# A change to a kernel

A Trainium2 kernel in Tile. Each change is traced through the code before it is run; then its result is given, and at the end why.

## The inputs

From the reference program:

~~~python
D_MODEL = 1024
BATCH = 1
SEQ = 2048
DEPTH = 2
GRID_W = 64
CTX_LEN = 256
N_MIXERS = 2
RMS_EPS = 1e-6
RW_HEAD = 64
RW_WIDTH = D_MODEL
RW_HEADS = RW_WIDTH // RW_HEAD
W_LORA = 64
A_LORA = 64
RW_IN_COLS = 4 * RW_WIDTH + 2 * (W_LORA + A_LORA)
RW_MIX_COLS = 3 * RW_WIDTH + 2 * (W_LORA + A_LORA)
GN_EPS = 64e-5
DA_HEADS = 8
DA_HEAD = 64
DA_VHEAD = 2 * DA_HEAD
DA_QW = DA_HEADS * 2 * DA_HEAD
DA_VW = DA_HEADS * DA_VHEAD
DA_GW = DA_VW
DA_IN_COLS = 2 * DA_QW + DA_VW + DA_GW
SUBLN_EPS = 1e-5
ROPE_THETA = 10000.0
ROPE_FREQS = DA_HEAD // 4
Q_BLOCK = 128
N_A = (DEPTH + 1) // 2
N_B = DEPTH // 2
kernel_name = "hybrid_rwkv7_diffattn_prefix_flow_block"
_drawn_inputs = setup_inputs
def setup_inputs(seed: int = 0) -> dict:
    key = jax.random.key(seed)
    ks = jax.random.split(key, 26)
    f32 = jnp.float32
    nrm = lambda k, shape, s: jax.random.normal(k, shape, f32) * s
    D = D_MODEL
    return {
        "x": nrm(ks[0], (BATCH, SEQ, D), 1.0),
        "c": nrm(ks[1], (BATCH, D), 1.0),
        "ctx": nrm(ks[2], (BATCH, CTX_LEN, D), 1.0),
        "c_ctx": nrm(ks[3], (D,), 1.0),
        "ada_w": nrm(ks[4], (DEPTH, D, 3 * D), 0.5 * D ** -0.5),
        "ada_b": nrm(ks[5], (DEPTH, 3 * D), 0.02),
        "norm_g": 1.0 + nrm(ks[6], (DEPTH, D), 0.02),
        "rw_in": nrm(ks[7], (N_A, D, RW_IN_COLS), D ** -0.5),
        "rw_mu": jax.random.uniform(ks[8], (N_A, RW_MIX_COLS), f32),
        "rw_w0": jax.random.uniform(ks[9], (N_A, 2, RW_WIDTH), f32, minval=-6.0, maxval=-1.0),
        "rw_w2": nrm(ks[10], (N_A, 2, W_LORA, RW_WIDTH), 0.1 * W_LORA ** -0.5),
        "rw_a0": nrm(ks[11], (N_A, 2, RW_WIDTH), 0.1),
        "rw_a2": nrm(ks[12], (N_A, 2, A_LORA, RW_WIDTH), 0.1 * A_LORA ** -0.5),
        "rw_kk": 0.85 + nrm(ks[13], (N_A, RW_WIDTH), 0.05),
        "rw_ka": 1.0 + nrm(ks[14], (N_A, RW_WIDTH), 0.05),
        "rw_rk": nrm(ks[15], (N_A, RW_HEADS, RW_HEAD), 0.1),
        "rw_gn_g": 1.0 + nrm(ks[16], (N_A, RW_WIDTH), 0.02),
        "rw_gn_b": nrm(ks[17], (N_A, RW_WIDTH), 0.02),
        "rw_out": nrm(ks[18], (N_A, RW_WIDTH, D), RW_WIDTH ** -0.5),
        "da_in": nrm(ks[19], (N_B, D, DA_IN_COLS), D ** -0.5),
        "da_qn": 1.0 + nrm(ks[20], (N_B, DA_HEAD), 0.02),
        "da_kn": 1.0 + nrm(ks[21], (N_B, DA_HEAD), 0.02),
        "da_lam": nrm(ks[22], (N_B, 4, DA_HEAD), 0.1),
        "da_subln": 1.0 + nrm(ks[23], (N_B, DA_VHEAD), 0.02),
        "da_out": nrm(ks[24], (N_B, DA_VW, D), DA_VW ** -0.5),
    }
def setup_inputs(seed=0):
    import zlib
    import numpy as np
    out = dict(_drawn_inputs(seed))
    spreads = {}
    factors = {'norm_g': 6.375,
     'rw_w2': 63.92,
     'rw_a0': 7.344,
     'rw_a2': 7.547,
     'rw_gn_g': 64.0,
     'rw_gn_b': 64.0,
     'da_qn': 56.609,
     'da_kn': 64.0,
     'da_lam': 8.0,
     'da_subln': 64.0,
     'rw_kk': 8.0}
    for name, (base, spread) in spreads.items():
        noise = np.random.default_rng([zlib.crc32(name.encode()), seed]).standard_normal(out[name].shape)
        drawn = base * np.exp(spread * noise) if base else spread * noise
        out[name] = jnp.asarray(drawn.astype(out[name].dtype))
    for name, factor in factors.items():
        out[name] = (out[name] * factor).astype(out[name].dtype)
    return out
~~~

## The kernel

This version passes the check below. Parts that the changes do not touch are left out, as marked.

~~~python
import itertools
import math
from contextlib import ExitStack, contextmanager
import numpy as np
import concourse.bass as bass
import concourse.tile as tile
from concourse import mybir
from concourse.masks import make_identity
F32 = mybir.dt.float32
F32R = mybir.dt.float32r
I32 = mybir.dt.int32
AF = mybir.ActivationFunctionType
ALU = mybir.AluOpType
AX = mybir.AxisListType
PSUM = bass.MemoryType.PSUM
DRAM = bass.MemoryType.DRAM
D = 1024
NCTX = 256
NLAT = 2048
T = NCTX + NLAT
KT = 8
# ... lines 22 to 27 left out
def bcast(ap, dim, n):
    ap = ap.unsqueeze(dim)
    shape = list(ap.shape)
    shape[dim] = n
    return ap.broadcast_to(shape)
# ... lines 33 to 48 left out
def rsqrt_steps(k, pool, s, n, tag, out=None, spread=None, c0=0, c1=None):
# ... lines 50 to 55 left out
    for it in range(3):
        nc.vector.tensor_tensor(t, y, y, op=ALU.mult)
        nc.vector.scalar_tensor_tensor(t, t, -0.5, s, op0=ALU.mult, op1=ALU.mult)
        if it == 2 and out is not None:
            nc.vector.scalar_tensor_tensor(
                out, bcast(t, 2, spread), 1.5, bcast(y, 2, spread), op0=ALU.add, op1=ALU.mult)
# ... lines 62 to 69 left out
def split_evac(k, dst_h, dst_l, ps):
    k.nc.scalar.copy(dst_h, ps)
    k.nc.vector.tensor_tensor(dst_l, ps, dst_h.bitcast(F32), op=ALU.subtract)
# ... lines 73 to 76 left out
def setup(k, st):
    nc, tc, I = k.nc, k.tc, k.I
    con = st.enter_context(tc.tile_pool(name="con", bufs=1))
# ... lines 80 to 83 left out
    with tc.tile_pool(name="p0", bufs=1) as p0, tc.tile_pool(name="p0w", bufs=3) as p0w, \
            tc.tile_pool(name="p0ps", bufs=2, space=PSUM) as pps:
        vecs = []
        for tag, lst in (("va", VEC_A), ("vb", VEC_B)):
            rows = p0.tile([128, 128], F32, name=f"rows_{tag}")
            nc.vector.memset(rows, 0.0)
            at = 0
            for name, i, n in lst:
                src = I[name]
# ... lines 93 to 96 left out
                nc.sync.dma_start(out=rows[at:at + n], in_=src.rearrange("(r p) -> r p", p=128))
                at += n
            ps = pps.tile([128, 512], F32, name="ps")
# ... lines 100 to 102 left out
            at = 0
            for name, i, n in lst:
                vecs.append(((name, i), v[:, at:at + n]))
                at += n
# ... lines 107 to 110 left out
        for j, nm in enumerate((("c", 0), ("c_ctx", None))):
# ... lines 112 to 115 left out
def modulation(k, layer, lo, hi, width, weights, acc, row, bank):
    nc = k.nc
    spot = lambda c: (slice(32 * (c % 4), 32 * (c % 4) + 2), c // 4)
    gate = slice(512 * lo - 2 * D, 512 * hi - 2 * D)
    for kt in range(KT):
        if lo >= 4 and kt == KT - 2:
            b = weights()[0:2]
            nc.sync.dma_start(out=b, in_=k.I["ada_b"][layer:layer + 1, 512 * lo:512 * hi].broadcast_to([2, 512 * (hi - lo)]))
        for c0 in range(lo, hi, width):
            w = weights()
            nc.sync.dma_start(out=w, in_=k.I["ada_w"][layer, kt * 128:(kt + 1) * 128, 512 * c0:512 * (c0 + width)])
# ... lines 127 to 131 left out
    if lo >= 4:
# ... lines 133 to 137 left out
        nc.sync.dma_start(out=k.S["gate"][layer][:, gate], in_=t)
        return
    ps = bank()
# ... lines 141 to 146 left out
    cs = slice(4 * lo, 4 * hi)
    mod = k.mod[layer]
    nc.vector.tensor_tensor(mod[:, cs], ps[:, 8 * lo:8 * hi].rearrange("p (a b) -> p a b", b=2),
                            bcast(k.vec[("ada_b", layer)][:, cs], 2, 2), op=ALU.add)
    if lo < 4:
        nc.vector.scalar_tensor_tensor(mod[:, 8:16, :], mod[:, 8:16, :], 1.0,
                                       bcast(k.vec[("norm_g", layer)], 2, 2), op0=ALU.add, op1=ALU.mult)
def load_gate(k, layer, which, out):
    k.nc.sync.dma_start(out=out, in_=k.S["gate"][layer][which:which + 1].broadcast_to([128, D]))
def norm_rows(k, pool, x, junk):
# ... lines 157 to 159 left out
    nc.vector.tensor_scalar(ss, ss, 1.0 / D, 1e-6, op0=ALU.mult, op1=ALU.add)
# ... lines 161 to 168 left out
    ps = psum()
# ... lines 170 to 185 left out
def src_rows(k, t0, n):
    if t0 < NCTX:
        return k.I["ctx"][0, t0:t0 + n, :]
    return k.I["x"][0, t0 - NCTX:t0 - NCTX + n, :]
def phase1(k):
    nc, tc, I, S = k.nc, k.tc, k.I, k.S
    vec = k.vec
    with ExitStack() as st:
        pool = lambda name, bufs, **kw: st.enter_context(tc.tile_pool(name=name, bufs=bufs, **kw))
        xp = pool("p1x", 2)
# ... lines 196 to 237 left out
        def prepare(i, pool, share):
            x = pool.tile([128, D], F32, name="x")
# ... lines 240 to 244 left out
            if 128 * i + 127 >= GROUPS[1][1][0][1]:
                nc.sync.dma_start(out=S["ht"][:, :, 128 * i:128 * i + 128], in_=h)
# ... lines 247 to 249 left out
        with tc.tile_pool(name="p1a", bufs=3) as wa, tc.tile_pool(name="p1f", bufs=7) as xf:
            first = [prepare(i, xf, 4) for i in range(7)]
            acc = [uqb()]
            for j, _ in enumerate(modulation(k, 0, 0, 4, 4, lambda: wa.tile([128, 2048], F32, name="ada"), acc,
                                             lambda: wa.tile([2, 512], F32, name="modrow"), msb)):
                if j < 7:
                    next(first[j])
# ... lines 257 to 259 left out
            for j in range(7):
                h = next(first[j])
                c = 1 + 128 * j if 128 * j < NCTX else 3 + 128 * j
                n = min(128, 772 - c)
                split_evac(k, hH[:, :, c:c + n], hL[:, :, c:c + n], h[:, :, :n])
        tiles = {i: prepare(i, xp, 0) for i in range(7, T // 128)}
        up = pool("p1u", 2)
        sp = pool("p1s", 1)
        def load_group(g):
            ew, loads, zeros, segs = GROUPS[g]
            for kt in range(KT):
                raw = (xp.tile([128, D], F32, name="x") if kt % 2 == 0 else
                       xp.tile([128, KT, 128], F32, name="ht").rearrange("p a b -> p (a b)"))
                for c in zeros:
                    nc.gpsimd.memset(raw[:, c:c + 1], 0.0)
                for c, t, n in loads:
                    nc.sync.dma_start(out=raw[:, c:c + n], in_=S["ht"][:, kt, t:t + n])
                split_evac(k, hH[:, kt, :ew], hL[:, kt, :ew], raw[:, :ew])
        ready = []
        columns = iter([c for _ in GROUPS for c in [4 * D, 4 * D + 128] +
                        [q * D + p * 128 for p in range(NPAIR) for q in (1, 0, 2, 3)]])
        def weights():
            for col in columns:
                wr = wp.tile([128, KT, 128], F32, name="wr", bufs=1)
                nc.sync.dma_start(out=wr, in_=I["rw_in"][0][:, col:col + 128].rearrange("(a p) c -> p a c", p=128))
                wH = wp.tile([128, KT, 128], F32R, name="wH")
                wL = wp.tile([128, KT, 128], F32R, name="wL")
                split_evac(k, wH, wL, wr)
                ready.append((col, wH, wL))
                return
        def project(col):
            at, wH, wL = ready.pop()
            assert at == col
            weights()
            acc = [mmb() for _ in blocks]
            for kt in range(KT):
                for wt, ht, last in ((wH, hH, False), (wH, hL, False), (wL, hH, True)):
                    for a, (b0, b1) in zip(acc, blocks):
                        nc.tensor.matmul(a[:, :b1 - b0], wt[:, kt, :], ht[:, kt, b0:b1],
                                         start=(kt == 0 and wt is wH and ht is hH), stop=(kt == KT - 1 and last))
            return acc
        def shifted(acc, mi, name, bufs=None):
# ... lines 302 to 304 left out
            m = up.tile([128, 768], F32, name=name, bufs=bufs)
            at = 0
            for c0, _, n in segs:
                sl = slice(at, at + n)
# ... lines 309 to 312 left out
                at += n
            return m
        def streams(d, g, p, pc, thw, tha, kk, km, rm, uks):
            nc.gpsimd.tensor_scalar(thw, thw, -HALF_DECAY, -HALF_DECAY, op0=ALU.mult, op1=ALU.add)
            cum, mk = (thw, smask[:, :768]) if d == 0 else (thw[:, ::-1], smask[:, 768:0:-1])
            nc.vector.tensor_tensor_scan(cum, mk, cum, 0.0, ALU.mult, ALU.add)
# ... lines 319 to 323 left out
            E2 = up.tile([128, 12, 64], F32, name="E2", bufs=1)
# ... lines 325 to 337 left out
            for t, nm in ((QR, "qr"), (BK, "bk")):
                yield lambda queue, t=t, nm=nm: queue.dma_start(
                    out=S[nm][d, 12 * g:12 * g + 12, :, p].rearrange("n c s t -> c n (s t)"),
                    in_=t.rearrange("c n s t -> c n (s t)"))
        w2s = []
        def lora_weights(p):
            cs = slice(p * 128, (p + 1) * 128)
            w2 = wp.tile([128, 4, 128], F32, name="w2r", bufs=1)
            for j, (nm, d) in enumerate((("rw_w2", 0), ("rw_w2", 1), ("rw_a2", 0), ("rw_a2", 1))):
                for half in range(2):
                    nc.sync.dma_start(out=w2[half * 64:half * 64 + 64, j, :], in_=I[nm][0, d, :, cs])
            w2H = wp.tile([128, 4, 128], F32R, name="w2H", bufs=1)
            w2L = wp.tile([128, 4, 128], F32R, name="w2L", bufs=1)
            split_evac(k, w2H, w2L, w2)
            w2s.append((w2H, w2L))
        gates, vtok = [None, None], None
        def bonus(p, pc, uks, rm, vm, gs, segs, out):
# ... lines 355 to 358 left out
            for b in range(2):
                ps = msb()
                bs = slice(384 * b, 384 * b + 384)
# ... lines 362 to 365 left out
            at = 0
            for c0, t0, n in segs:
                sl = slice(at, at + n)
# ... lines 369 to 371 left out
                out.dma_start(out=S["sgg"][:, p, t0:t0 + n], in_=sg[:, c0:c0 + n])
                at += n
            out.dma_start(out=S["bv"][:, p, gs], in_=bv)
        pending = iter(())
        for g in range(len(GROUPS)):
            ew, _, _, segs = GROUPS[g]
            blocks = ((0, 386), (386, ew))
            gs = slice(768 * g, 768 * g + 768)
# ... lines 380 to 386 left out
            for j, nm in enumerate(("w", "a")):
                acc = project(4 * D + 128 * j)
# ... lines 389 to 394 left out
                for d in range(2):
                    s = sp.tile([128, 768], F32R, name=f"st_{nm}{d}")
                    me, other = (slice(0, 64), slice(64, 128)) if d == 0 else (slice(64, 128), slice(0, 64))
# ... lines 398 to 400 left out
            def lora_out(d, j, w2H, w2L, p):
                nm, bias = (("w", hw0), ("a", ha0))[j]
                dst = up.tile([128, 768], F32, name=f"th{nm}", bufs=2)
                for b in range(2):
                    ps = uqb()
                    bs = slice(384 * b, 384 * b + 384)
                    for h, wt in enumerate((w2H, w2L)):
# ... lines 408 to 412 left out
            for p in range(NPAIR):
                pc = slice(p, p + 1)
                w2H, w2L = w2s.pop()
                acc = project(D + p * 128)
                km = shifted(acc, 8 + p, "km")
                sq = up.tile([128, 768], F32, name="kt", bufs=1)
# ... lines 419 to 433 left out
                rsb = up.tile([128, 12, 64], F32, name="kt", bufs=1)
                rsqrt(k, up, ss, 12, "kk", out=rsb, spread=64)
                acc = project(2 * D + p * 128)
                vm = shifted(acc, 16 + p, "vm")
                thw.append(lora_out(1, 0, w2H, w2L, p))
                kk = up.tile([128, 768], F32, name="kk", bufs=1)
                for b in range(2):
# ... lines 441 to 445 left out
                    bs = slice(384 * b, 384 * b + 384)
# ... lines 447 to 453 left out
                def by_token(vtok):
                    if p % 2 == 0:
                        vtok = up.tile([128, 6, 2, 2, 64], F32, name="vtok", bufs=1)
# ... lines 457 to 463 left out
                    if p % 2 == 1:
# ... lines 465 to 467 left out
                        nc.vector.scalar_tensor_tensor(heads, bcast(total, 2, 64), -1.0 / 64, heads,
                                                       op0=ALU.mult, op1=ALU.add)
                        for a in range(2):
                            c0 = a * 512 + (p - 1) * 64
                            nc.sync.dma_start(out=S["v"][gs, c0:c0 + 128].rearrange("(j p) c -> p j c", p=128),
# ... lines 473 to 489 left out
                gacc = project(3 * D + p * 128)
                sg = up.tile([128, 772], F32, name="sg", bufs=1)
# ... lines 492 to 509 left out
def causal_masks(k, pool):
    nc = k.nc
    mk = pool.tile([128, 2, 2, 64], F32, name="causal")
    nc.vector.memset(mk, 1.0)
    for d in range(2):
        for slot in range(2):
            strict = slot == d
            for half in range(2):
                v = mk[half * 64:half * 64 + 64, d, slot]
# ... lines 519 to 521 left out
    return mk
# ... lines 523 to 525 left out
def phase2(k):
    nc, tc, S = k.nc, k.tc, k.S
    ident = k.ident
    LO, HI = slice(0, 64), slice(64, 128)
    LEAD = 9
    with ExitStack() as st:
        pool = lambda name, bufs, **kw: st.enter_context(tc.tile_pool(name=name, bufs=bufs, **kw))
        c0 = pool("p2z", 1)
        cx = pool("p2x", 1)
        cb = pool("p2b", 1)
        ca = pool("p2a", 1)
        ip = pool("p2i", 1)
        pb = pool("p2pb", LEAD // 2 + 2)
        c2 = [pool(f"p2c{i}", 1) for i in range(3, LEAD + 2)]
        kp = pool("p2k", 2)
        rp = pool("p2r", 3)
        rs = pool("p2rs", 2)
        sc = pool("p2sc", 3, space=PSUM)
        xo = pool("p2xo", 2, space=PSUM)
        ch = pool("p2ch", 3, space=PSUM)
        Xs = [cx.tile([128, 16, 64], F32, name=f"X{d}") for d in range(2)]
        Tt = cx.tile([128, 32, 32], F32, name="Tt")
        brow = (LO, HI)
        krow = (HI, LO)
        f2 = lambda ap: ap.rearrange("p a b -> p (a b)")
        ji = "p i j -> p j i"
        wide = [128, NPAIR, 2, 64]
        space = lambda pool, name: pool.tile(wide, F32, name=name)
        BAs, BBs, LAs, LBs = ([space(c0, f"{name}0")] for name in ("BA", "BB", "LA", "LB"))
        for i in range(1, LEAD + 1):
            for ring, name in ((LAs, "LA"), (LBs, "LB"), (BAs, "BA"), (BBs, "BB")):
                if i == 1 or ring is LAs or ring is LBs:
                    ring.append(space(c2[i - 3] if i > 2 else cb if i == 1 and name[0] == "L" else ca, f"{name}{i}"))
        Dg = c2[-1].tile([128, 32, 32], F32, name="Dg")
        U = c2[-1].tile([128, 32, 64], F32, name="U")
        def load(s):
            d, n = s % 2, ORDER[s % 2][s // 2]
            LA, LB = LAs[s % (LEAD + 1)], LBs[s % (LEAD + 1)]
            BA, BB = BAs[s % 2], BBs[s % 2]
            for t, nm, rows in ((BA, "bk", LO), (LA, "qr", LO), (BB, "bk", HI), (LB, "qr", HI)):
                nc.sync.dma_start(out=t[rows], in_=S[nm][d, n, rows])
            return LA, LB, BA, BB
        def scores(d, par, loaded, A32, E, Pb):
            LA, LB, BA, BB = loaded
            yield LA, LB, Pb
            br, kr = brow[d], krow[d]
            for ab in range(2):
                L, B = ((LA, BA), (LB, BB))[ab]
                for q in range(2):
                    ps = sc.tile([128, 4, 2, 64], F32, name="scps")
                    for j in range(4):
                        p = 4 * q + j
                        nc.tensor.matmul(f2(ps[:, j]), f2(B[:, p]), f2(L[:, p]), start=(j == 0), stop=True,
                                         skip_group_check=True)
# ... lines 580 to 594 stand in the diff
            nc.vector.transpose(N[LO], A32[LO])
            nc.vector.transpose(N[HI].rearrange(ji), A32[HI])
            nc.gpsimd.affine_select(out=N, in_=N, pattern=[[1, 32], [-1, 32]], base=-1, channel_multiplier=0,
                                    compare_op=ALU.is_ge, fill=0.0)
            yield N
            for m in range(1, 31):
                t = ip.tile([128, 31 - m, m], F32, name="rank1")
                eng.tensor_tensor(t, bcast(N[:, m + 1:32, m], 2, m), bcast(N[:, m, 0:m], 1, 31 - m), op=ALU.mult)
                eng.tensor_tensor(N[:, m + 1:32, 0:m], N[:, m + 1:32, 0:m], t, op=ALU.subtract)
                if m % 2 == 0:
                    yield
            nc.gpsimd.memset(N.rearrange("p i j -> p (i j)")[:, 0:1024:33], -1.0)
        def unpack(N):
            lanes = lambda g: slice(32 * g, 32 * g + 32)
            nc.vector.transpose(Tt[lanes(0)].rearrange(ji), N[lanes(0)].rearrange(ji))
            yield
            nc.vector.transpose(Tt[lanes(3)].rearrange(ji), N[lanes(3)])
            yield
            nc.vector.transpose(Dg[LO].rearrange(ji), N[LO])
            yield
            nc.vector.transpose(Dg[HI].rearrange(ji), N[HI].rearrange(ji))
            yield
        parts = ((slice(0, 32), slice(32, 64), slice(32, 64)), (slice(96, 128), slice(64, 96), slice(0, 32)))
        def join_rows(E, par):
            cs = slice(16 * par, 16 * par + 16)
            ps = ch.tile([128, 16, 32], F32, name="chps")
            for h in range(16):
                c = 16 * par + h
                for e, m, uc in parts:
                    nc.tensor.matmul(ps[m, h], E[e, c], Tt[e, c], start=(h == 0), stop=True, skip_group_check=True)
            for e, m, uc in parts:
                nc.scalar.copy(Tt[m, cs], ps[m])
        def join(par):
            cs = slice(16 * par, 16 * par + 16)
            for g in range(4):
                r = slice(32 * g, 32 * g + 32)
                nc.vector.tensor_scalar(U[r, cs, 32 * (g % 2):32 * (g % 2) + 32], Dg[r, cs], -1.0, None,
                                        op0=ALU.mult)
            yield
            ps = ch.tile([128, 16, 32], F32, name="chps")
            for h in range(16):
                c = 16 * par + h
                for e, m, uc in parts:
                    nc.tensor.matmul(ps[e, h], Tt[m, c], U[m, c, uc], start=(h == 0), stop=True, skip_group_check=True)
            for e, m, uc in parts:
                nc.scalar.copy(U[e, cs, uc], ps[e])
            yield
        def load_keys(q):
            d, n = q % 2, ORDER[q % 2][q // 2]
            t = kp.tile(wide, F32, name="BK")
            nc.sync.dma_start(out=t, in_=S["bk"][d, n])
            return t
        def new_rx(i, d):
            RX = rp.tile([128, 16, 64], F32, name="RX")
            n = ORDER[d][i]
            rows = S["v"][64 * n:64 * n + 64].rearrange("t (h v) -> t h v", v=64)
# ... lines 651 to 660 left out
        def chain(i, d, par, prep, KB):
            n = ORDER[d][i]
            LA, LB, Pb = prep
            br, kr = brow[d], krow[d]
# ... lines 665 to 667 left out
            nc.sync.dma_start(out=RS[kr], in_=S["v"][64 * n:64 * n + 64].rearrange("t (h v) -> t h v", v=64))
# ... lines 669 to 672 left out
            for ab in range(2):
                ps = xo.tile([128, 8, 64], F32, name="xops")
                px.append(ps)
                L = (LA, LB)[ab]
                for p in range(8):
                    for rows, slot in ((br, d), (kr, 1 - d)):
                        nc.tensor.matmul(ps[rows, p], L[:, p, slot], RXi[:, 8 * ab + p], start=(p == 0), stop=False,
                                         skip_group_check=True)
                nc.scalar.copy(Xs[d][br, 8 * ab:8 * ab + 8], ps[br])
            yield
            pa = ch.tile([128, 8, 64], F32, name="chps")
            for p in range(8):
                for ab in range(2):
                    h = 8 * ab + p
                    nc.tensor.matmul(pa[brow[ab], p], U[:, 16 * par + h], Xs[d][:, h], start=(p == 0), stop=True,
                                     skip_group_check=True)
            for ab in range(2):
                nc.scalar.mul(RS[br, 8 * ab:8 * ab + 8], pa[brow[ab]], -1.0)
            yield
            pS = ch.tile([128, 8, 64], F32, name="chps")
            if not last:
                for p in range(8):
                    for ab in range(2):
                        nc.tensor.matmul(pS[brow[ab], p], KB[:, p, ab], RS[:, 8 * ab + p], start=(p == 0), stop=True,
                                         skip_group_check=True)
            for ab in range(2):
                for p in range(8):
                    h = 8 * ab + p
                    nc.tensor.matmul(px[ab][kr, p], Pb[br, h], RS[br, h], start=False, stop=True,
                                     skip_group_check=True)
            for ab in range(2):
                rows = brow[ab]
                hs = slice(8 * ab, 8 * ab + 8)
                if not last:
                    nc.vector.tensor_tensor(RXi[rows, hs], pS[rows], RXi[rows, hs], op=ALU.add)
                    nc.vector.tensor_tensor(RXn[rows, hs], RXi[rows, hs], bcast(k.dec[rows, d, n], 2, 64), op=ALU.mult)
                nc.scalar.copy(RS[kr, hs], px[ab][kr])
            (nc.sync if i + 4 < NCH else nc.scalar).dma_start(
                out=S["o"][d, 64 * n:64 * n + 64].rearrange("t (h v) -> t h v", v=64), in_=RS[kr])
# ... lines 712 to 717 left out
        for i in range(LEAD + 1):
# ... lines 719 to 721 left out
            if i == 0:
                mk = causal_masks(k, ca)
# ... lines 724 to 730 left out
        for d in range(2):
            nc.gpsimd.memset(Xs[d][krow[d]], 0.0)
        late = None
        turn = itertools.cycle((("BK", kp), ("RS", rs)))
        def spare():
            name, pool = next(turn)
            return pool.tile([128, D], F32, name=name)
# ... lines 738 to 741 left out
        at = (nq - LEAD) % (LEAD + 1)
        done = itertools.cycle((BAs[0], BBs[0], LAs[at], LBs[at]))
# ... lines 744 to 748 left out
        with in_order(k, mybir.EngineType.PE, mybir.EngineType.DVE, mybir.EngineType.Activation, mybir.EngineType.Pool):
            for q in range(-LEAD, nq):
# ... lines 751 to 771 left out
                if s < nq:
                    if s % 4 == 0:
                        tiles[s // 4] = [ip.tile([128, 32, 32], F32, name="A32", bufs=1),
                                         ip.tile([128, 32, 32], F32, name="E", bufs=2), None]
                    A32, E, _ = tiles[s // 4]
                    if s % 2 == 0:
                        Pb = pb.tile([128, 16, 64], F32, name="Pb")
                    g = scores(s % 2, s // 2 % 2, loaded.pop(s), A32, E, Pb)
                    prep[s] = step(g)
                who = {"u": u, "j": j, "b": b, "c": c, "g": g}
                for at, name in enumerate(MAIN):
# ... lines 783 to 785 left out
                    if s >= nq and at in TAIL:
                        step(mods[1])
                    if -5 <= q < 0 and at in FILL:
# ... lines 789 to 800 left out
def split_weights(k, raw_pool, dst_h, dst_l, src, kts=4):
    n = src.shape[1]
    for k0 in range(0, KT, kts):
        raw = raw_pool.tile([128, kts, n], F32, name="wraw")
        k.nc.sync.dma_start(out=raw, in_=src[k0 * 128:(k0 + kts) * 128].rearrange("(a p) c -> p a c", p=128))
        split_evac(k, dst_h[:, k0:k0 + kts], dst_l[:, k0:k0 + kts], raw)
def matmul_split(k, ps, sH, sL, mH, mL, k0=0, k1=KT):
# ... lines 808 to 811 left out
READ = "H A M0 B B N A B M1 R R R B G A N L M2 N N M3"
def readout(k):
    nc, tc, S = k.nc, k.tc, k.S
    with ExitStack() as st:
        pool = lambda name, bufs, **kw: st.enter_context(tc.tile_pool(name=name, bufs=bufs, **kw))
# ... lines 817 to 819 left out
        xp = pool("p3x", 3)
# ... lines 821 to 829 left out
        ab = lambda t: t.rearrange("p (a b) v -> p a b v", a=2)
        gates = k.gates
        wH, wL = ([wps[half].tile([128, KT, 512], F32R, name=name) for half in range(2)] for name in ("woH", "woL"))
        eps = small.tile([128, 17], F32, name="eps", bufs=1)
        nc.vector.memset(eps[:, :16], 64e-5)
        nc.vector.memset(eps[:, 16:], 1e-6)
        def rows(i):
            ts = slice(128 * i, 128 * i + 128)
# ... lines 838 to 841 left out
            nc.sync.dma_start(out=flat(of), in_=S["o"][0, ts])
            nc.sync.dma_start(out=flat(ob), in_=S["o"][1, ts])
            nc.sync.dma_start(out=sgg, in_=S["sgg"][:, :, ts])
            nc.sync.dma_start(out=bv, in_=S["bv"][:, :, ts])
# ... lines 846 to 853 left out
            nc.vector.tensor_tensor(yn.rearrange("p b (a v) -> p a b v", a=2), ab(of), ab(bcast(rstd, 2, 64)),
                                    op=ALU.mult)
            yield
            for half in range(2):
                hs = slice(4 * half, 4 * half + 4)
# ... lines 859 to 870 left out
        def product(i, yH, yL):
            which = 1 if 128 * i < NCTX else 0
            x = xp.tile([128, D], F32, name="x")
            nc.sync.dma_start(out=x, in_=src_rows(k, 128 * i, 128))
            def products():
                for half in range(2):
                    ps = mmb()
                    for k0 in range(0, KT, 4):
                        matmul_split(k, ps, lambda kt: yH[:, kt], lambda kt: yL[:, kt], lambda kt: wH[half][:, kt],
                                     lambda kt: wL[half][:, kt], k0, k0 + 4)
                        yield ps
            def sums(half, ps):
                cs = slice(512 * half, 512 * half + 512)
                t = sp.tile([128, 512], F32, name="gated")
                nc.vector.tensor_tensor(t, ps, gates[which][:, cs], op=ALU.mult)
                nc.gpsimd.tensor_tensor(x[:, cs], x[:, cs], t, op=ALU.add)
                if half == 1 and which == 0:
                    nc.sync.dma_start(out=S["x1"][128 * i - NCTX:128 * i - NCTX + 128], in_=x)
            def norms():
# ... lines 890 to 897 left out
                nc.sync.dma_start(out=S["ht"][:, :, 128 * i:128 * i + 128], in_=h)
            return products(), sums, norms()
        N = T // 128
        order = (1, 0, *range(2, N))
        todo = [rows(i) for i in order]
        raws = {}
        def fetch(q):
            if q % 2 == 0:
                raws[q] = [k.raw.tile([128, 4, 256], F32, name="wraw") for _ in range(2)]
            else:
                raws[q] = [flat(k.raw.tile([128, KT, 128], F32, name="hraw")).rearrange("p (a c) -> p a c", c=256)
                           for _ in range(2)]
            for j, raw in enumerate(raws[q]):
                nc.sync.dma_start(out=raw, in_=k.I["rw_out"][0][512 * j:512 * j + 512, 256 * q:256 * q + 256]
                                  .rearrange("(a p) c -> p a c", p=128))
        def split(q):
            for j, raw in enumerate(raws.pop(q)):
                at = slice(4 * j, 4 * j + 4)
                cs = slice(256 * (q % 2), 256 * (q % 2) + 256)
                split_evac(k, wH[q // 2][:, at, cs], wL[q // 2][:, at, cs], raw)
# ... lines 918 to 932 left out
        with in_order(k, *engines):
            ahead(todo[0])
            ahead(todo[1])
            for q in range(4):
                fetch(q)
                if q == 1:
                    for which in range(2):
                        load_gate(k, 0, which, gates[which])
# ... lines 941 to 949 left out
        with in_order(k, *engines):
            for j in range(N + 1):
                nxt = todo[j + 1] if j + 1 < N else none
                after = todo[j + 2] if j + 2 < N else none
                far = todo[j + 3] if j + 3 < N else none
                stat.s = small.tile([128, 17], F32, name="stat")
                root = roots(0 if j + 2 < N else 16, 17 if j else 16)
                if j < N:
# ... lines 958 to 961 left out
                for what in READ.split():
# ... lines 963 to 965 left out
                    elif kind == "L":
                        step(far)
                    elif kind == "B" and j + 1 < N:
# ... lines 969 to 971 left out
                    elif kind == "G" and j < N:
# ... lines 973 to 975 left out
                    elif kind == "N":
# ... lines 977 to 981 left out
                if N > j >= N - 4 and j % 2 == 0:
                    in_weights(k, k.early, k.ahead, (j - N + 4) // 2)
                if N > j >= N - 3 and j % 2 == 1:
                    k.rows.append(in_rows(k, NCTX + 128 * len(k.rows)))
def in_weights(k, pool, ready, n):
    if n % 2 == 0:
        ready.append([pool.tile([128, KT, 512], F32R, name=name) for name in ("wH", "wL")])
    wH, wL = (t[:, :, 256 * (n % 2):256 * (n % 2) + 256] for t in ready[-1])
    cs = slice(256 * (n % 16), 256 * (n % 16) + 256)
    split_weights(k, k.raw, wH, wL, k.I["da_in"][0][:, cs])
def in_rows(k, t0):
    raw = k.raw.tile([128, KT, 128], F32, name="hraw")
    k.nc.sync.dma_start(out=raw, in_=k.S["ht"][:, :, t0:t0 + 128])
    return raw
# ... lines 996 to 1007 left out
def project1(k):
    nc, tc, I, S = k.nc, k.tc, k.I, k.S
    with ExitStack() as st:
        pool = lambda name, bufs, **kw: st.enter_context(tc.tile_pool(name=name, bufs=bufs, **kw))
# ... lines 1012 to 1018 left out
        for j, nm in enumerate(("da_qn", "da_kn")):
            g = cp.tile([128, 64], F32, name=nm)
            nc.sync.dma_start(out=g, in_=I[nm].broadcast_to([128, 64]))
# ... lines 1022 to 1025 left out
        nc.sync.dma_start(out=sub, in_=I["da_subln"].broadcast_to([128, 128]))
# ... lines 1027 to 1034 left out
        def store(c, t0, out):
            kind = "qqkkvvgg"[c]
            r0 = t0 - NCTX if kind in "qg" else t0
            nc.sync.dma_start(out=S[{"q": "q", "k": "k", "v": "v1", "g": "sg1"}[kind]]
                              [r0:r0 + 128, 512 * (c % 2):512 * (c % 2) + 512], in_=out)
        def normed(c, g, tab, pair):
            n = len(pair)
            sqs = []
            ss = ep.tile([128, 2, 8], F32, name="ss", bufs=2)
            for j, (i, ps) in enumerate(pair):
# ... lines 1045 to 1053 left out
            for j, (i, ps) in enumerate(pair):
                y = ep.tile([128, 512], F32, name="out")
                y3 = y.rearrange("p (a b) -> p a b", b=64)
                nc.vector.tensor_tensor(y3, ps.rearrange("p (a b) -> p a b", b=64),
                                        bcast(rs[:, 8 * j:8 * j + 8], 2, 64), op=ALU.mult)
                nc.gpsimd.tensor_tensor(sqs[j], y3, bcast(tb[:, 1, i], 1, 8), op=ALU.mult)
                ys.append((y, y3))
            for j, (i, ps) in enumerate(pair):
                nc.vector.tensor_tensor(ys[j][1], ys[j][1], bcast(tb[:, 0, i], 1, 8), op=ALU.mult)
            half2 = lambda t: t.rearrange("p a (b h f) -> p (a b) h f", b=2, h=2)
            for j, (i, ps) in enumerate(pair):
                nc.vector.tensor_tensor(half2(ys[j][1]), half2(ys[j][1]), half2(sqs[j])[:, :, ::-1, :], op=ALU.add)
                store(c, GRP * g + 128 * i, ys[j][0])
        def rotation(g):
            rope = rp.tile([128, 2, GT, 64], F32, name="rope")
            for r in range(2):
                nc.sync.dma_start(out=rope[:, r],
                                  in_=I["rope"][r, GRP * g:GRP * g + GRP].rearrange("(i p) e -> p i e", p=128))
            tab = [rp.tile([128, 2, GT, 64], F32, name=f"tab{j}") for j in range(2)]
            for j in range(2):
                nc.vector.tensor_tensor(tab[j].rearrange("p r i e -> p (r i) e"), rope.rearrange("p r i e -> p (r i) e"),
                                        bcast(gains[j], 1, 2 * GT), op=ALU.mult)
            return tab
        for g in range(T // GRP):
            for c in range(8):
                kind = "qqkkvvgg"[c]
                wH, wL = ready.pop()
                pair = []
                skip = NCTX // 128 if g == 0 else 0
                for at, i in enumerate((*range(skip, GT), *range(skip))):
                    t0 = GRP * g + 128 * i
                    ts = slice(128 * i, 128 * i + 128)
                    if c == 0:
                        raw = k.rows.pop(0) if k.rows else in_rows(k, t0)
                        split_evac(k, hH[:, :, ts], hL[:, :, ts], raw)
                    if c == 0 and at == 1:
                        tab = rotation(g)
                    if at in (GT // 3, 2 * GT // 3):
# ... lines 1092 to 1095 left out
                    matmul_split(k, ps, lambda kt: hH[:, kt, ts], lambda kt: hL[:, kt, ts], lambda kt: wH[:, kt],
                                 lambda kt: wL[:, kt])
# ... lines 1098 to 1106 left out
                    else:
# ... lines 1108 to 1110 left out
                        nc.gpsimd.tensor_tensor(v, v, bcast(sub, 1, 4), op=ALU.mult)
# ... lines 1112 to 1115 left out
QTL = NLAT // 128
# ... lines 1117 to 1119 left out
STEP = "C0@0T0a+J T1a P0 J T2a E0 P1 C1@0T3a K4 S P2 T4a Q P3 Q E1 P4 Q L X"
def attention(k):
    nc, tc, I, S = k.nc, k.tc, k.I, k.S
    with ExitStack() as st:
        pool = lambda name, bufs, **kw: st.enter_context(tc.tile_pool(name=name, bufs=bufs, **kw))
# ... lines 1125 to 1136 left out
        nc.sync.dma_start(out=lv.rearrange("p a b -> p (a b)"),
                          in_=I["da_lam"].rearrange("o a b -> o (a b)").broadcast_to([128, 256]))
# ... lines 1139 to 1145 left out
        def load_head(h):
            hs = slice(128 * h, 128 * h + 128)
# ... lines 1148 to 1150 left out
            for c in range(2):
                k2 = rp.tile([128, KTL, 2, 64], F32, name=f"k2{c}", bufs=1)
                for a in range(2):
                    nc.sync.dma_start(out=k2[:, :, a], in_=tile3(S["k"])[:, :, 64 * c:64 * c + 64])
                H.k2.append(k2)
            H.v = kp.tile([128, KTL, 128], F32, name="v")
            nc.sync.dma_start(out=H.v, in_=tile3(S["v1"]))
            H.sg = rp.tile([128, QTL, 128], F32, name="sg")
            nc.sync.dma_start(out=H.sg, in_=tile3(S["sg1"]))
# ... lines 1160 to 1178 left out
        def query(n):
            h, t = divmod(n, QTL)
            q2 = qp.tile([128, 2, 2, 64], F32, name="q2")
            for a in range(2):
                nc.sync.dma_start(out=q2[:, :, a], in_=S["q"][128 * t:128 * t + 128, 128 * h:128 * h + 128]
# ... lines 1184 to 1196 left out
        def scores(n, c, between):
            h, t = divmod(n, QTL)
            qh, ql = queries[n]
            cs = slice(128 * c, 128 * c + 128)
            if c == 0:
                tiles[n] = [pp.tile([128, T], F32, name="p0", bufs=3), pp.tile([128, T], F32, name="p1")]
            m = None
            for g, (g0, g1) in enumerate(zip(GROUP, GROUP[1:])):
                s = sc.tile([128, -(-(g1 - g0) // 512) * 512], F32, name=f"sc{g}")
                for b0 in range(g0, g1, 512):
                    b1 = min(b0 + 512, g1)
                    ks = heads[h].ks[c][:, b0:b1]
                    nc.tensor.matmul(s[:, b0 - g0:b1 - g0], qh[:, cs], ks, start=True, stop=False)
                    nc.tensor.matmul(s[:, b0 - g0:b1 - g0], ql[:, cs], ks, start=False, stop=True)
# ... lines 1211 to 1230 left out
        def values(n):
# ... lines 1232 to 1235 left out
            at = {}
            def transpose(b, eng):
# ... lines 1238 to 1241 left out
                at[b] = ap.tile([128, 512], F32, name="at", bufs=4)
                (eng.copy if eng is nc.scalar else eng.tensor_copy)(at[b][:, :b1 - b0], ps[:, :b1 - b0])
            def product(b):
                b0, b1 = BANKS[b]
                for c in range(b0, b1, 128):
                    nc.tensor.matmul(acc, at[b][:, c - b0:c - b0 + 128], H.v[:, c // 128], start=(c == 0),
# ... lines 1248 to 1250 left out
            def square():
                sq = sp.tile([128, 128], F32, name="sq", bufs=1)
                nc.scalar.activation(sq, H.o[:, t], AF.Square, accum_out=H.ss[:, t:t + 1])
            return transpose, product, close, square
        def readout1(h, t0, t1):
            H = heads[h]
            ts = slice(t0, t1)
            n = t1 - t0
            rz = sp.tile([128, n], F32, name=f"rz{n}")
            nc.vector.reciprocal(rz, H.z0[:, ts])
            ss = sp.tile([128, n], F32, name=f"rss{n}")
            nc.vector.tensor_tensor(ss, H.ss[:, ts], rz, op=ALU.mult)
# ... lines 1263 to 1268 left out
            for c in range(t0, t1, 4 if t0 == 0 else 2):
                cs = slice(c, c + (4 if t0 == 0 else 2))
                eng = nc.gpsimd
                eng.tensor_tensor(H.o[:, cs], H.o[:, cs], H.sg[:, cs], op=ALU.mult)
                eng.tensor_tensor(H.o[:, cs], H.o[:, cs], bcast(y[:, cs.start - t0:cs.stop - t0], 2, 128), op=ALU.mult)
                yield
            nc.sync.dma_start(out=S["y"][128 * t0:128 * t1, 128 * h:128 * h + 128].rearrange("(j p) e -> p j e", p=128),
                              in_=H.o[:, ts])
        nh = getattr(k, "nheads", 8)
        N = nh * QTL
# ... lines 1279 to 1281 left out
        qs = [query(n) for n in range(N)]
# ... lines 1283 to 1288 left out
        ends.update({N - 5: (0, QTL - 4), N - 1: (QTL - 4, QTL)})
        zs = {}
        none = iter(())
        kgen, rgen, square = none, none, None
        skip = lambda *a: None
        with in_order(k, mybir.EngineType.PE, mybir.EngineType.DVE, mybir.EngineType.Activation, mybir.EngineType.Pool):
            for n in range(N + 2):
                h, t = divmod(n, QTL)
                if t == 2 and h + 1 < nh:
                    load_head(h + 1)
                    kgen = keys(h + 1)
                transpose, product, close, old = skip, skip, skip, square
                if n >= 2:
                    transpose, product, close, square = values(n - 2)
                joint = combine(n - 1, *zs.pop(n - 1)) if 1 <= n <= N else none
                state = {}
                def do(what):
                    kind, arg = what[0], what[1:]
                    if kind == "T":
                        transpose(int(arg[0]), nc.scalar if arg[1] == "a" else nc.vector)
                    elif kind == "P":
                        product(int(arg))
                    elif kind == "C":
                        c, *rest = arg.split("@")
                        between = {int(r[0]): r[1:].split("+") for r in rest}
                        if n < N:
                            state[c] = scores(n, int(c), {b: lambda ws=ws: [do(w) for w in ws] for b, ws in between.items()})
                        else:
                            for ws in between.values():
                                for w in ws:
                                    do(w)
                    elif kind == "E":
                        if n < N:
                            z = exponentials(n, int(arg), state[arg])
                            zs.setdefault(n, []).append(z)
                    elif kind == "Q":
                        if n + 2 < N:
                            next(qs[n + 2])
                    elif kind == "L":
                        if n + 3 < N:
                            next(qs[n + 3])
                    elif kind == "J":
                        next(joint, None)
                    elif kind == "S":
                        if old:
                            old()
                    elif kind == "X":
                        close()
                    elif kind == "K":
                        if t >= int(arg):
                            next(kgen, None)
                    else:
# ... lines 1341 to 1346 stand in the diff
                    square()
                    square = None
# ... lines 1349 to 1354 stand in the diff
    nc, tc, S = k.nc, k.tc, k.S
    with ExitStack() as st:
# ... lines 1357 to 1363 stand in the diff
        tp = pool("p6t", 3, space=PSUM)
        wH = wp.tile([128, KT, D], F32R, name="woH")
# ... lines 1366 to 1374 stand in the diff
            for half in range(2):
                hs = slice(4 * half, 4 * half + 4)
                ps = tp.tile([128, 4, 128], F32, name="tps")
                for j in range(4):
                    kt = 4 * half + j
                    nc.tensor.transpose(ps[:, j], y[:, kt * 128:(kt + 1) * 128], k.ident)
                split_evac(k, yH[:, hs], yL[:, hs], ps)
            return x, yH, yL
        def products(group, n, before):
            for half in range(2):
                cs = slice(512 * half, 512 * half + 512)
                acc = [mm.tile([128, 512], F32, name="mmps") for _ in group]
                w = D // n
                for c in range(0, 512, w):
                    before((512 * half + c) // w)
                    qs = slice(512 * half + c, 512 * half + c + w)
                    for ps, (i, (x, yH, yL)) in zip(acc, group):
                        matmul_split(k, ps[:, c:c + w], lambda kt: yH[:, kt], lambda kt: yL[:, kt],
                                     lambda kt: wH[:, kt, qs], lambda kt: wL[:, kt, qs])
                for ps, (i, (x, yH, yL)) in zip(acc, group):
                    t = sp.tile([128, 512], F32, name="gated")
                    nc.vector.tensor_tensor(t, ps, gate[:, cs], op=ALU.mult)
                    nc.vector.tensor_tensor(x[:, cs], x[:, cs], t, op=ALU.add)
            for i, (x, yH, yL) in group:
# ... lines 1399 to 1409 stand in the diff
SCRATCH = {
    "ht": [128, KT, T],
    "qr": [2, NCH, 128, NPAIR, 2, 64],
    "bk": [2, NCH, 128, NPAIR, 2, 64],
    "bv": [128, NPAIR, T],
    "sgg": [128, NPAIR, T],
    "v": [T, D],
    "o": [2, T, D],
    "x1": [NLAT, D],
    "q": [NLAT, D],
    "k": [T, D],
    "v1": [T, D],
    "sg1": [NLAT, D],
    "y": [NLAT, D],
    "gate": [2, 2, D],
}
def block(tc, ins, out):
    with ExitStack() as st:
        k = Ctx()
        k.nc, k.tc, k.I, k.out = tc.nc, tc, ins, out
        dram = st.enter_context(tc.tile_pool(name="scratch", bufs=1, space=DRAM))
        k.S = {name: dram.tile(shape, F32, name=f"s_{name}") for name, shape in SCRATCH.items()}
        setup(k, st)
        k.dec = k.con.tile([128, 2, NCH, NPAIR], F32, name="dec")
        phase1(k)
        phase2(k)
        with tc.tile_pool(name="early", bufs=1) as k.early, tc.tile_pool(name="gates", bufs=1) as gates, \
                tc.tile_pool(name="raw", bufs=2) as k.raw:
            k.ahead, k.rows = [], []
# ... lines 1439 to 1446 stand in the diff
def kernel(**inputs):
    import concourse.bacc as bacc
    from concourse.bass_utils import run_bass_kernel_spmd
    nc = bacc.Bacc("TRN2", target_bir_lowering=False, num_devices=1)
    arrays = {f"in_{name}_dram": np.ascontiguousarray(inputs[name]) for name in NAMES}
    arrays["in_rope_dram"] = rope_tables()
    ins = {name: nc.dram_tensor(f"in_{name}_dram", arrays[f"in_{name}_dram"].shape, F32, kind="ExternalInput").ap()
           for name in NAMES + ["rope"]}
    out = nc.dram_tensor("out_0_dram", (1, NLAT, D), F32, kind="ExternalOutput").ap()
    with tile.TileContext(nc) as tc:
        block(tc, ins, out[0])
    r = run_bass_kernel_spmd(nc, [arrays], core_ids=[0])
    return r.results[0]["out_0_dram"]
~~~

## The check

Each version is built for the chip and then run in the instruction-level simulator with its race detector on. The run must end, and the outputs must be finite and agree with the reference within bounds. A version can fail by a data race, a semaphore race, a deadlock, NaN or inf, wrong values, a read of memory that it has not written, or a refusal by the build. The simulator fills memory that was never written with NaN and refuses most reads of bytes that still belong to an earlier tile. Tile gives a tile its slot at its first write; tiles of one tag take their slots in the order in which the code first writes them, while other ready work may be reordered; a deadlock over slots is found when the kernel is built. The race detector takes semaphore waits and drains, with what follows from them, as order. Queue order serves between TensorE's matmuls and transposes, except in the row-tile case below; on another engine it does not order a compute instruction's write after an earlier compute instruction's read, whatever the distance. It also counts as data races, when nothing orders them, two engines on one PSUM bank and 32-partition quadrant, reads included; two matmuls from different row tiles of one tiling mode into one bank and quadrant; and two Pool instructions in which different Q7 cores both read or both write the same 16 partitions, the cores being counted from each operand's start partition. A wait on an engine's compute instruction covers its earlier compute instructions. Most reads of SBUF or PSUM bytes last written under another tensor's name are refused, padding included.

## Change 1, to the kernel above

~~~diff
--- before.py
+++ after.py
@@ -580,15 +580,15 @@
                     prs = slice(4 * q, 4 * q + 4)
                     h0 = 8 * ab + 4 * q
                     c0 = 16 * par + h0
-                    nc.vector.tensor_tensor(L[krow[ab], prs], ps[kr], bcast(mk[kr, d], 1, 4), op=ALU.mult)
-                    nc.vector.tensor_tensor(Pb[br, h0:h0 + 4], ps[br, :, 1 - d], bcast(mk[br, d, 1 - d], 1, 4),
-                                            op=ALU.mult)
                     for blk in range(2):
                         r = slice(br.start + 32 * blk, br.start + 32 * blk + 32)
                         nc.scalar.copy(A32[r, :, c0:c0 + 4].rearrange("p t c -> p c t"),
                                        ps[r, :, d, 32 * blk:32 * blk + 32])
                     e, ec = (slice(0, 32), slice(32, 64)) if d == 0 else (slice(96, 128), slice(0, 32))
                     nc.scalar.copy(E[e, c0:c0 + 4, :], ps[e, :, d, ec])
+                    nc.vector.tensor_tensor(L[krow[ab], prs], ps[kr], bcast(mk[kr, d], 1, 4), op=ALU.mult)
+                    nc.vector.tensor_tensor(Pb[br, h0:h0 + 4], ps[br, :, 1 - d], bcast(mk[br, d, 1 - d], 1, 4),
+                                            op=ALU.mult)
                     yield
         def invert(A32, eng):
             N = ip.tile([128, 32, 32], F32, name="N", bufs=2)
@@ -1341,6 +1341,13 @@
                         raise ValueError(what)
                 for what in STEP.split():
                     do(what)
+                if n == N - 12:
+                    k.da_out = [k.first.tile([128, 4, 256], F32, name=f"wraw{j}") for j in range(2)]
+                    for j, raw in enumerate(k.da_out):
+                        nc.sync.dma_start(out=raw, in_=I["da_out"][0][512 * j:512 * j + 512, :256]
+                                          .rearrange("(a p) c -> p a c", p=128))
+                    k.gate1 = k.first.tile([128, D], F32, name="gate1")
+                    load_gate(k, 1, 0, k.gate1)
                 for _ in range(2 if n > N - 4 else 1):
                     next(rgen, None)
                 if n - 2 in ends:
@@ -1349,6 +1356,8 @@
                     for _ in rgen:
                         pass
                     rgen = readout1((n - 2) // QTL, *ends[n - 2])
+            k.y0 = k.first.tile([128, D], F32, name="y0")
+            nc.sync.dma_start(out=k.y0, in_=S["y"][0:128])
             for _ in rgen:
                 pass
 def finish(k):
@@ -1357,7 +1366,6 @@
         pool = lambda name, bufs, **kw: st.enter_context(tc.tile_pool(name=name, bufs=bufs, **kw))
         wp = pool("p6w", 1)
         wr = pool("p6r", 2)
-        mp = pool("p6m", 1)
         xp = pool("p6x", 5)
         sp = pool("p6s", 2)
         mm = pool("p6mm", 4, space=PSUM)
@@ -1366,9 +1374,11 @@
         wL = wp.tile([128, KT, D], F32R, name="woL")
         def rows(i):
             ts = slice(128 * i, 128 * i + 128)
-            y = xp.tile([128, D], F32, name="y")
             x = xp.tile([128, D], F32, name="x")
-            nc.sync.dma_start(out=y, in_=S["y"][ts])
+            y = k.y0
+            if i:
+                y = xp.tile([128, D], F32, name="y")
+                nc.sync.dma_start(out=y, in_=S["y"][ts])
             nc.sync.dma_start(out=x, in_=S["x1"][ts])
             yH = xp.tile([128, KT, 128], F32R, name="yH")
             yL = xp.tile([128, KT, 128], F32R, name="yL")
@@ -1399,11 +1409,15 @@
                 nc.sync.dma_start(out=k.out[128 * i:128 * i + 128], in_=x)
         def weights(q):
             cs = slice(256 * q, 256 * q + 256)
-            split_weights(k, wr, wH[:, :, cs], wL[:, :, cs], k.I["da_out"][0][:, cs])
+            if q:
+                split_weights(k, wr, wH[:, :, cs], wL[:, :, cs], k.I["da_out"][0][:, cs])
+                return
+            for j, raw in enumerate(k.da_out):
+                at = slice(4 * j, 4 * j + 4)
+                split_evac(k, wH[:, at, cs], wL[:, at, cs], raw)
         weights(0)
         first = [(i, rows(i)) for i in range(4)]
-        gate = mp.tile([128, D], F32, name="gate")
-        load_gate(k, 1, 0, gate)
+        gate = k.gate1
         products(first, 4, lambda q: weights(q) if q else None)
         for i in range(4, QTL):
             products([(i, rows(i))], 2, lambda q: None)
@@ -1439,8 +1453,9 @@
             k.gates = [gates.tile([128, D], F32, name=f"gate{which}") for which in range(2)]
             readout(k)
             project1(k)
-        attention(k)
-        finish(k)
+        with tc.tile_pool(name="p6e", bufs=1) as k.first:
+            attention(k)
+            finish(k)
 NAMES = ["x", "c", "ctx", "c_ctx", "ada_w", "ada_b", "norm_g", "rw_in", "rw_mu", "rw_w0", "rw_w2", "rw_a0", "rw_a2",
          "rw_kk", "rw_ka", "rw_rk", "rw_gn_g", "rw_gn_b", "rw_out", "da_in", "da_qn", "da_kn", "da_lam", "da_subln",
          "da_out"]
~~~

### Trace

1. The hunks in order.
 - Hunk 1, `scores` in phase 2: the two VectorE reads of `ps` (writing `L` and `Pb`) move below the ScalarE copies into `A32` and `E`. This touches tag `scps` (3 PSUM slots), `A32` (1 slot), `E` (2 slots) and `Pb`.
 - Hunk 2, `attention` at `n == N - 12`: new tiles `wraw0`, `wraw1` and `gate1` in `k.first`, filled by sync DMAs from `I["da_out"]` and `S["gate"]`.
 - Hunk 3, after the attention loop: `y0` in `k.first`, loaded from `S["y"][0:128]`, ahead of the last `for _ in rgen`.
 - Hunk 4: pool `p6m` is removed.
 - Hunk 5: `rows(0)` uses `k.y0`.
 - Hunk 6: `weights(0)` splits `k.da_out`, and the gate becomes `k.gate1`.
 - Hunk 7: pool `p6e`, `bufs=1`, surrounds `attention` and `finish`.

2. Hunk 1, data. The five reads of `ps` per trip take the same slices as before. Take d=0, ab=0, q=0, so kr is 64:128 and br is 0:64. ScalarE reads `ps[r, :, 0, ...]` for r=0:32 and 32:64, then `ps[0:32, :, 0, 32:64]`. VectorE then reads `ps[64:128]` and `ps[0:64, :, 1]`. No moved line reads what another moved line writes: `A32`, `E`, `L` and `Pb` are four tensors. The last trip (ab=1, q=1) has h0=12 and c0=16*par+12, so `c0:c0+4` ends at 16 or 32, inside the 32 columns. Values are unchanged.

3. Hunk 1, banks. `scps` is 4·2·64·4 = 2048 bytes, one bank. Can ScalarE and VectorE now read bank and quadrant 0 together? The Trainium skill (PSUM) says a read against a read on one bank and quadrant collides. Tile serialises any pair of two engines on one bank within a tensor, whichever comes first. Formerly ScalarE waited for VectorE; now VectorE waits for ScalarE. The next matmul into that slot waits for the tile's release, which depends on all five readers. `L[krow[ab], prs]` overwrites rows that the matmuls of the same p read as the moving operand. The VectorE write follows a read of `ps`, so it still follows those matmuls.

4. Hunk 1, deadlock. `in_order` pins PE, DVE, Activation and Pool each to code order. ScalarE's own sequence and VectorE's own sequence are the same as before; only the cross edge turns. The new chain is: VectorE's `L` product waits for the `A32` and `E` copies, which may wait for a slot.
 - `A32` has one slot. Its old tile's readers are the two `nc.vector.transpose` lines at the head of `invert`. If those came later in code than the new copy, VectorE would block behind itself. A new `A32` is created at `s % 4 == 0`, after the earlier group's four sets.
 - `E` has two slots. With s = q + 9, group m is scored at q = 4m-9 to 4m-6, and group m+2 begins at q = 4m-1. Its first `E` copy needs the `join_rows` matmuls of group m, whose result feeds `U` for the chain at q = 4m. If those matmuls stood later in code than the copy, with a `Tt` transpose of `unpack` between, a cycle would arise. The lines that place these steps (751 to 771, 783 to 785) are left out. In the passing kernel ScalarE already stops at that same copy, with the chain's `Xs` copies on the same queue. Nothing printed places the readers later. No cycle follows from the printed lines, but this place stays the less certain one.

5. Hunk 2. N = 8·16 = 128, so the branch runs once, at n=116. `I["da_out"][0][0:512, :256]` rearranged by `(a p) c -> p a c` is [128, 4, 256], matching the tile; j=1 takes rows 512:1024. The names `I`, `S`, `nc` and `tc` are locals of `attention`. `j` and `raw` are loop variables that no printed closure of `attention` reads across trips. `load_gate(k, 1, 0, k.gate1)` reads `S["gate"][1][0:1]`, which `modulation` writes by `dma_start(out=k.S["gate"][layer][:, gate], in_=t)`. Is that write earlier in code? Its call for layer 1 is left out. The printed `spare` and `done` buffers in phase 2 serve such calls, and no letter of `STEP` belongs to one. The load moves only from the start of `finish` to the end of `attention`, and the dependency on the scratch tile carries it.

6. Hunk 3. Are all stores to `S["y"]` rows 0 to 127 traced before this load? `ends.update({N - 5: (0, QTL - 4), N - 1: (QTL - 4, QTL)})` with QTL=16 gives head 7 its rows 0 to 1535 in a reader started at n = N-3 = 125. At n = 126, 127, 128 and 129 it takes two steps each. At n = 129, n-2 = 127 is in `ends`, so `for _ in rgen: pass` exhausts it, at the latest, before `rgen = readout1(7, 12, 16)`. Its final `nc.sync.dma_start(out=S["y"][0:1536, ...])` therefore stands above the `y0` load. Earlier heads' readers were drained each time a new one replaced them. The reader still open writes rows 1536 to 2047, which are disjoint from 0:128. Store and load may run on the same queue, and the Trainium skill (DMA) says that alone orders nothing; Tile's semaphore from the recorded overlap on the DRAM tile is the order.

7. Hunks 4 to 6. `rows(0)` transposes `k.y0[:, kt*128:...]`, a fully written [128, 1024] tile. For i ≥ 1, `y` is allocated and loaded as before. Tag `y` loses one allocation of 16, harmless with 5 slots. `weights(0)` calls `split_evac` on `wH[:, 0:4, 0:256]` and `wH[:, 4:8, 0:256]` with [128, 4, 256] sources: the same shapes and engines as `split_weights` with `kts=4`. `products` multiplies by `gate[:, cs]`, now `k.gate1`, filled over all 128 partitions by the broadcast. Nothing printed uses `mp` any more.

8. Hunk 7, slots and space. Four different names in a one-slot pool, each written once, so no slot wait exists. Growth is 4·4096 = 16 KiB per partition. In `finish`: 64 KiB weights + 8 wraw + 80 for `p6x` + 4 `gated` + 16 = 172 KiB plus `con`, under about 208. In `attention` the total cannot be formed, since several pool sizes are left out. Printed tiles with plausible doubles give about 160 to 170 KiB, which leaves room. `early`, `gates` and `raw` close before `p6e` opens.

9. Weighing. No fault is certain on the printed lines. The riskiest new access is the early `y0` load, closed, at the latest, by the drain of `rgen` at n=129 ahead of `readout1(7, 12, 16)`. Behind it stand the turned ScalarE-to-VectorE edge with `E`'s two slots, and attention's space. The forecast is a pass.

Verdict before the run: it passes the check (chance of passing: 87 in 100).

### Result

The version passed the check. It also gave the right result on a Trainium2 chip.

## Why change 1 passed

A near version produced NaN or inf:

~~~text
NonfiniteError: s_y_69 has 16384 nan elements, 12.5%
~~~

From that version to this one:

~~~diff
--- before.py
+++ after.py
@@ -1349,7 +1349,4 @@
                     k.gate1 = k.first.tile([128, D], F32, name="gate1")
                     load_gate(k, 1, 0, k.gate1)
-                if n == N + 1:
-                    k.y0 = k.first.tile([128, D], F32, name="y0")
-                    nc.sync.dma_start(out=k.y0, in_=S["y"][0:128])
                 for _ in range(2 if n > N - 4 else 1):
                     next(rgen, None)
@@ -1360,4 +1357,6 @@
                         pass
                     rgen = readout1((n - 2) // QTL, *ends[n - 2])
+            k.y0 = k.first.tile([128, D], F32, name="y0")
+            nc.sync.dma_start(out=k.y0, in_=S["y"][0:128])
             for _ in rgen:
                 pass
~~~

The place most easily broken is the load of `k.y0` from `S["y"][0:128]`. It must stand in the code after all eight heads have traced their stores of those rows, because Tile builds the dependency from the order in which the accesses are traced.

Head 7 stores rows 0 to 1535 only at the end of `readout1(7, 0, 12)`, started at n = N-3 = 125. `for _ in rgen: pass` at n = 129, where n-2 = 127 is in `ends`, drives it, at the latest, through its closing `nc.sync.dma_start(out=S["y"][128 * t0:128 * t1, ...])`. The passing version loads after the loop, so that store precedes the load and Tile waits on it. The reader still open writes rows 1536 to 2047.

The near version put the load under `if n == N + 1:`, above that trip's `next(rgen, None)` calls and drain. Its message fits: 16384 elements are 128 rows by 128 columns, 12.5% of 128 by 1024, one head's columns never yet written, likely head 7's. Six steps had run (n = 126, 127, 128). The printed loop of `readout1(7, 0, 12)` yields only three times, so a store still untraced after six steps means at least three more yields in the left-out part of `readout1`. The rule comes from the code and the message.

The trace in hindsight. The forecast was right. Step 6 decided it: the drain at n = 129, at the latest, puts head 7's store of rows 0 to 1535 above the `y0` load, and the near version's NaN shows that this order is what matters. Recounted: 4 tiles of 4 KiB are 16 KiB, and 64 + 8 + 80 + 4 + 16 = 172.

The pass settles the doubts left open in step 4 about the turned ScalarE-to-VectorE edge and the `E` slots, in step 5 about the layer 1 gate being written earlier, and in step 8 about space in `attention`. Step 4 rested on left-out lines for where s, `invert` and `join_rows` fall; step 5 on the unseen call of `modulation`; step 8's 160 to 170 KiB was a guess.

To carry over. When a load of a scratch tensor is moved earlier, next to generators that store to it, count the steps each generator has taken and find the line that drains it: the load must stand in the code after the store of every row and column it reads.
